# A change to a kernel

A Trainium2 kernel in Tile for eight cores. Each change is traced through the code before it is run; then its result is given, and at the end why.

## The inputs

From the reference program:

~~~python
D_MODEL = 1024
BATCH = 1
SEQ = 2048
DEPTH = 1
MIX_WIDTH = D_MODEL
GLA_WIDTH = MIX_WIDTH // 2
GMLP_WIDTH = MIX_WIDTH - GLA_WIDTH
GLA_HEADS = 4
GLA_DV = GLA_WIDTH // GLA_HEADS
GLA_DK = GLA_DV // 2
GLA_KEY_WIDTH = GLA_HEADS * GLA_DK
GLA_LOWRANK = 16
GLA_TAU = 16.0
GLA_CHUNK = 64
GMLP_GROUPS = 4
GMLP_GROUP_DIM = GMLP_WIDTH // GMLP_GROUPS
GMLP_CHUNK = 128
D_FF = int(math.ceil(8 * D_MODEL / 3 / 256) * 256)
EPS = 1e-6
PROJ_SIZES = [GLA_KEY_WIDTH, GLA_KEY_WIDTH, GLA_WIDTH, GLA_WIDTH,
              GLA_LOWRANK, GLA_LOWRANK, 2 * GMLP_WIDTH]
PROJ_WIDTH = sum(PROJ_SIZES)
PROJ_SPLITS = [int(v) for v in np.cumsum(PROJ_SIZES)[:-1]]
kernel_name = "hybrid_gla_gmlp_encoder_block"
_first_inputs = setup_float32
_narrow_inputs = setup_float32
~~~

The reference program's inputs, by name, type and shape, before any split over the cores:

~~~text
x: bfloat16 [1, 2048, 1024]
norm1_g: bfloat16 [1, 1024]
w_in: bfloat16 [1, 1024, 2592]
w_decay_f: bfloat16 [1, 16, 256]
b_decay_f: bfloat16 [1, 256]
w_decay_b: bfloat16 [1, 16, 256]
b_decay_b: bfloat16 [1, 256]
gla_norm_g: bfloat16 [1, 512]
gmlp_ln_g: bfloat16 [1, 512]
gmlp_ln_b: bfloat16 [1, 512]
w_spatial: bfloat16 [1, 4, 128, 128]
b_spatial: bfloat16 [1, 4, 128]
w_out: bfloat16 [1, 1024, 1024]
norm2_g: bfloat16 [1, 1024]
w_gate: bfloat16 [1, 1024, 2816]
w_up: bfloat16 [1, 1024, 2816]
w_down: bfloat16 [1, 2816, 1024]
final_norm_g: bfloat16 [1024]
~~~

## The kernel

This version passes the check below. Lines that stand in the diff are not repeated here, as marked.

~~~python
# ... lines 1 to 4 stand in the diff
    get_dma_mask_from_physical,
    logical_to_physical_core_id,
# ... lines 7 to 16 stand in the diff
    m = np.zeros((8, 2, 8, 8), np.float32)
    v = np.zeros((8, 2, 8), np.float32)
    for r in range(8):
        for j in range(8):
            v[r, 0, j] = j < r
            v[r, 1, j] = j > r
            for i in range(8):
# ... lines 24 to 29 stand in the diff
    x = ins["x"]
# ... lines 31 to 39 stand in the diff
        rot = es.enter_context(tc.sbuf_pool(name="rot", bufs=3))
        ga_cm = tc.sbuf_pool(name="ga", bufs=1)
        ga = ga_cm.__enter__()
        ps = es.enter_context(tc.psum_pool(name="ps", bufs=6))
        psh = es.enter_context(tc.psum_pool(name="psh", bufs=2))
# ... lines 45 to 53 stand in the diff
            sy.dma_start(
                out=t[:], in_=w[:, c0 : c0 + 256].rearrange("(k p) n -> p k n", p=128)
            )
            return t
        def load_wide(w, k0, c0, nk=4, nn=512):
            t = wp.tile([128, nk, nn], BF, name="w")
            sy.dma_start(
                out=t[:],
                in_=w[k0 * 128 : (k0 + nk) * 128, c0 : c0 + nn].rearrange(
                    "(k p) n -> p k n", p=128
                ),
            )
# ... lines 66 to 84 stand in the diff
        pool.dma_start(out=wsp[:], in_=ins["w_spatial"][0].rearrange("g i j -> i g j"))
        bsp = cst.tile([1, 512], BF, name="bsp")
        pool.dma_start(out=bsp[:], in_=ins["b_spatial"][:, :, :].rearrange("l g i -> l (g i)"))
# ... lines 88 to 94 stand in the diff
        w_out = ins["w_out"][0]
# ... lines 96 to 313 stand in the diff
            for t in range(2):
                pe.matmul(sp[:, t * 128 : (t + 1) * 128], vn[:, t, g * 128 : (g + 1) * 128],
                          wspT[:, g, :], start=True, stop=True)
            sb = rot.tile([128, 2, 128], BF, name="sb")
            dve.scalar_tensor_tensor(sb[:], sp[:].rearrange("p (t i) -> p t i", t=2),
                                     gvt[:, 20 + g : 21 + g],
# ... lines 320 to 441 stand in the diff
        cc = es.enter_context(
# ... lines 443 to 481 stand in the diff
                    for r in range(1, 8):
                        sp_ = logical_to_physical_core_id(arm.logical + r, arm.node_id_4, trn_type="TRN2")
                        masks.append(bin(get_dma_mask_from_physical(sp_, arm.pa.phys)).count("1"))
                    sy.dma_start(out=out[0, t * 128 : (t + 1) * 128, :], in_=res[t][:])
                    cc.wait_entry_barrier(synchronizes=[rcv[t][:]])
                    cc.wait_inc(cc.sems[t], sum(masks), acquire=[rcv[t][:]])
                    for r in range(1, 8):
                        sy.dma_start(out=out[0, r * 256 + t * 128 : r * 256 + (t + 1) * 128, :],
                                     in_=rcv[t][:, r, :])
                else:
                    dst = logical_to_physical_core_id(arm.logical - rank, arm.node_id_4, trn_type="TRN2")
                    pa = PhysicalAddress.from_phys(dst, node_id=arm.node_id_4)
                    cc.remote_dma(rcv[t][:, rank, :], res[t][:], remote_sem=cc.sems[t],
                                  pid=pa.pnc, routing_id=pa.rid,
                                  dma_engine_mask=get_dma_mask_from_physical(arm.pa.phys, dst))
~~~

## The check

Each version is built for the chip and then run in the instruction-level simulator with its race detector on. The run must end, and the outputs must be finite and agree with the reference within bounds. A version can fail by a data race, a semaphore race, a deadlock, NaN or inf, wrong values, a read of memory that it has not written, or a refusal by the build. The simulator fills memory that was never written with NaN and refuses most reads of bytes that still belong to an earlier tile. Tile gives a tile its slot at its first write; tiles of one tag take their slots in the order in which the code first writes them, while other ready work may be reordered; a deadlock over slots is found when the kernel is built.

## Change 1, to the kernel above

~~~diff
--- before.py
+++ after.py
@@ -1,4 +1,6 @@
 import numpy as np
+import ml_dtypes
+from contextlib import ExitStack
 from concourse import bass, mybir
 from concourse.libnrt import (
     PhysicalAddress,
@@ -7,10 +9,12 @@
 )
 BF = mybir.dt.bfloat16
 F32 = mybir.dt.float32
+U16 = mybir.dt.uint16
 ACT = mybir.ActivationFunctionType
 ALU = mybir.AluOpType
+ENG = mybir.EngineType
 EPS = 1e-6
-NW = 21
+NW = 26
 def input_shard_spec():
     return {"x": (None, ("core_a", "core_b", "hbm"), None)}
 def _core_tables():
@@ -24,6 +28,29 @@
                 m[r, 0, j, i] = j < i < r
                 m[r, 1, j, i] = r < i < j
     return np.concatenate([m.reshape(8, 128), v.reshape(8, 16)], axis=1)
+def _constants():
+    s = np.arange(128)[:, None]
+    t = np.arange(128)[None, :]
+    ident = (s == t) * 1.0
+    mf = (s <= t) * 1.0 - (s <= 63)
+    mb = (s >= t) * 1.0 - (s >= 64)
+    kf = (s <= t) * 1.0
+    kb = (s >= t) * 1.0
+    one = np.ones(128)
+    ex = np.zeros((128, 2, 2, 8))
+    cm = [(s[:, 0] <= 63) * 1.0, (s[:, 0] >= 64) * 1.0]
+    for d in range(2):
+        near, far = (0, 1) if d == 0 else (1, 0)
+        ex[:, near, d, near] += cm[d]
+        ex[:, far, d, far] += cm[d]
+        ex[:, near, d, far] += one
+        ex[:, near, d, 2 + near] += one - cm[d]
+        ex[:, far, d, 2 + near] += one
+        ex[:, far, d, 2 + far] += one - cm[d]
+        ex[:, near, d, 4] += one - cm[d]
+        ex[:, far, d, 4] += cm[d]
+        ex[:, :, d, 5] = 1.0
+    return np.concatenate([ident, mf, mb, kf, kb, ex.reshape(128, 32)], axis=1).astype(ml_dtypes.bfloat16)
 def kernel(tc, ins, outs):
     nc = tc.nc
     out = outs[0]
@@ -31,9 +58,10 @@
     sy, act, dve, pe, pool = nc.sync, nc.scalar, nc.vector, nc.tensor, nc.gpsimd
     groups = [list(range(8))]
     table = nc.inline_tensor(_core_tables(), name="core_tables")
+    consts = nc.inline_tensor(_constants(), name="consts")
     pid = nc.gpsimd.partition_id()
-    from contextlib import ExitStack
     with ExitStack() as es:
+        es.enter_context(tc.manual_schedule(engines={ENG.PE, ENG.Activation, ENG.DVE}))
         cst = es.enter_context(tc.sbuf_pool(name="cst", bufs=1))
         wp = es.enter_context(tc.sbuf_pool(name="wp", bufs=NW))
         wk = es.enter_context(tc.sbuf_pool(name="wk", bufs=1))
@@ -45,9 +73,16 @@
         def P(shape=(128, 512), dtype=F32, hold=False):
             pl = psh if hold else ps
             return pl.tile(list(shape), dtype, name="hold" if hold else "mm")
+        act.preload_act_table_set("natural_log_exp_and_others")
         xs = wk.tile([128, 2, 1024], BF, name="xs")
-        for t in range(2):
-            sy.dma_start(out=xs[:, t, :], in_=x[0, t * 128 : (t + 1) * 128, :])
+        cb = cst.tile([128, 672], BF, name="cb")
+        gv_rows = cst.tile([24, 128], BF, name="gv_rows")
+        wdec = cst.tile([33, 512], BF, name="wdec")
+        dve.memset(wdec[:], 0.0)
+        sy.dma_start(out=xs[:, 0, :], in_=x[0, 0:128, :])
+        act.dma_start(out=xs[:, 1, :], in_=x[0, 128:256, :])
+        sy.dma_start(out=cb[:], in_=consts[:, :])
+        act.dma_start(out=gv_rows[0:8, :], in_=ins["norm1_g"][:, :].rearrange("l (k p) -> (l k) p", p=128))
         w_in = ins["w_in"][0]
         def load_cols(w, c0):
             t = wp.tile([128, 8, 256], BF, name="w")
@@ -66,19 +101,16 @@
             return t
         wlr = cst.tile([128, 8, 32], BF, name="wlr")
         sy.dma_start(out=wlr[:], in_=w_in[:, 1536:1568].rearrange("(k p) n -> p k n", p=128))
-        wq = load_cols(w_in, 0)
+        act.dma_start(out=wdec[0:16, 0:256], in_=ins["w_decay_f"][0])
+        act.dma_start(out=wdec[16:32, 256:512], in_=ins["w_decay_b"][0])
+        act.dma_start(out=wdec[32:33, 0:256], in_=ins["b_decay_f"][:, :])
+        act.dma_start(out=wdec[32:33, 256:512], in_=ins["b_decay_b"][:, :])
         wkk = load_cols(w_in, 256)
-        gv_rows = cst.tile([24, 128], BF, name="gv_rows")
-        pool.dma_start(out=gv_rows[0:8, :], in_=ins["norm1_g"][:, :].rearrange("l (k p) -> (l k) p", p=128))
         pool.dma_start(out=gv_rows[8:16, :], in_=ins["norm2_g"][:, :].rearrange("l (k p) -> (l k) p", p=128))
         pool.dma_start(out=gv_rows[16:20, :], in_=ins["gla_norm_g"][:, :].rearrange("l (k p) -> (l k) p", p=128))
         pool.dma_start(out=gv_rows[20:24, :], in_=ins["gmlp_ln_g"][:, :].rearrange("l (k p) -> (l k) p", p=128))
-        wdec = cst.tile([33, 512], BF, name="wdec")
-        dve.memset(wdec[:], 0.0)
-        pool.dma_start(out=wdec[0:16, 0:256], in_=ins["w_decay_f"][0])
-        pool.dma_start(out=wdec[16:32, 256:512], in_=ins["w_decay_b"][0])
-        pool.dma_start(out=wdec[32:33, 0:256], in_=ins["b_decay_f"][:, :])
-        pool.dma_start(out=wdec[32:33, 256:512], in_=ins["b_decay_b"][:, :])
+        wv = [load_wide(w_in, 4 * h, 512) for h in range(2)]
+        wq = load_cols(w_in, 0)
         tab = cst.tile([128, 144], F32, name="tab")
         pool.dma_start(out=tab[:], in_=table[bass.ds(pid, 1), :].to_broadcast([128, 144]))
         wsp = cst.tile([128, 4, 128], BF, name="wsp")
@@ -88,7 +120,6 @@
         lnb = cst.tile([128, 512], BF, name="lnb")
         pool.dma_start(out=lnb[:], in_=ins["gmlp_ln_b"][:, :].to_broadcast([128, 512]))
         gfin = cst.tile([128, 1024], BF, name="gfin")
-        wv = [load_wide(w_in, 4 * h, 512) for h in range(2)]
         wgv = [load_wide(w_in, 4 * h, 2080) for h in range(2)]
         wgu = [load_cols(w_in, 1568 + 256 * h) for h in range(2)]
         whg = [load_cols(w_in, 1024 + 256 * h) for h in range(2)]
@@ -96,218 +127,238 @@
         wo = {}
         for c in (2, 3, 0, 1):
             wo[c] = load_wide(w_out, 2 * c, 0, nk=2, nn=1024)
-        ident = cst.tile([128, 128], BF, name="ident")
-        pool.memset(ident[:], 1.0)
-        pool.affine_select(out=ident[:], in_=ident[:], compare_op=ALU.is_equal, fill=0.0,
-                           base=0, pattern=[[-1, 128]], channel_multiplier=1)
-        msk = cst.tile([128, 2, 128], BF, name="msk")
-        pool.memset(msk[:], 1.0)
-        pool.affine_select(out=msk[:, 0, :], in_=msk[:, 0, :], compare_op=ALU.is_ge, fill=0.0,
-                           base=0, pattern=[[1, 128]], channel_multiplier=-1)
-        pool.affine_select(out=msk[:, 1, :], in_=msk[:, 1, :], compare_op=ALU.is_ge, fill=0.0,
-                           base=0, pattern=[[-1, 128]], channel_multiplier=1)
+        ident = cb[:, 0:128]
+        dmat = [cb[:, 128:256], cb[:, 256:384]]
+        msk = cb[:, 384:640].rearrange("p (d t) -> p d t", d=2)
+        excol = cb[:, 640:672].rearrange("p (n d c) -> p n d c", n=2, d=2)
         onesb = cst.tile([128, 128], BF, name="onesb")
         dve.memset(onesb[:], 1.0)
-        rst = cst.tile([128, 512], F32, name="rst")
-        dve.memset(rst[:], 1.0)
-        dve.memset(rst[:].rearrange("p (n t) -> p n t", t=128)[:, :, 0:1], 0.0)
         epst = cst.tile([128, 1], F32, name="epst")
         dve.memset(epst[:], EPS)
+        mh = cst.tile([128, 1], F32, name="mh")
+        dve.memset(mh[:], -0.5)
         lrT = cst.tile([33, 256], BF, name="lrT")
         dve.memset(lrT[32:33, :], 1.0)
         junk = wk.tile([128, 1024], BF, name="junk")
-        junk2 = ga.tile([128, 1024], BF, name="junk2")
-        ss1 = wk.tile([128, 2], F32, name="ss1")
-        act.activation(junk[:], xs[:, 0, :], ACT.Square, accum_out=ss1[:, 0:1])
-        dve.scalar_tensor_tensor(junk2[:], xs[:, 1, :], 1.0, xs[:, 1, :], ALU.mult, ALU.mult,
-                                 accum_out=ss1[:, 1:2])
+        junk2 = wk.tile([128, 1024], BF, name="junk2")
+        def sumsq_act(dst, src, cs):
+            act.activation(junk[:, cs], src, ACT.Square, accum_out=dst)
+        def sumsq_dve(dst, src, cs):
+            dve.scalar_tensor_tensor(junk2[:, cs], src, 1.0, src, ALU.mult, ALU.mult, accum_out=dst)
+        lo, hi = slice(0, 512), slice(512, 1024)
+        ss1 = wk.tile([128, 2, 2], F32, name="ss1")
         rs1 = wk.tile([128, 2], F32, name="rs1")
-        act.activation(rs1[:], ss1[:], ACT.Sqrt, bias=epst[:], scale=1.0 / 1024)
-        dve.reciprocal(rs1[:], rs1[:])
         dg1 = wk.tile([128, 2, 128], BF, name="dg1")
         for t in range(2):
-            dve.tensor_scalar(dg1[:, t, :], ident[:], rs1[:, t : t + 1], None, ALU.mult)
-        gvt_ps = P((128, 24), BF)
-        pe.transpose(gvt_ps[:], gv_rows[:], ident[0:24, 0:24])
-        gvt = cst.tile([128, 24], F32, name="gvt")
-        dve.tensor_copy(gvt[:], gvt_ps[:])
+            sumsq_act(ss1[:, t, 0:1], xs[:, t, lo], lo)
+            sumsq_dve(ss1[:, t, 1:2], xs[:, t, hi], hi)
+        def rstd(dst, s2, diag):
+            dve.tensor_add(dst, s2[:, 0:1], s2[:, 1:2])
+            act.activation(dst, dst, ACT.Ln, bias=epst[:], scale=1.0 / 1024)
+            act.activation(dst, dst, ACT.Exp, scale=-0.5)
+            dve.tensor_scalar(diag, ident, dst, None, ALU.mult)
+        for t in range(2):
+            rstd(rs1[:, t : t + 1], ss1[:, t, :], dg1[:, t, :])
+        g1_ps = P((128, 8), BF)
+        pe.transpose(g1_ps[:], gv_rows[0:8, :], ident[0:8, 0:8])
+        g1 = cst.tile([128, 8], F32, name="g1")
+        dve.tensor_copy(g1[:], g1_ps[:])
         hT = ga.tile([128, 8, 256], BF, name="hT")
-        def transposed(dst, src, diag, gcol):
-            for k2 in range(4):
-                pt = P((128, 2, 256))
-                for kk in range(2):
-                    k = 2 * k2 + kk
-                    for t in range(2):
-                        pe.matmul(pt[:, kk, t * 128 : (t + 1) * 128],
-                                  src[:, t, k * 128 : (k + 1) * 128], diag[:, t, :],
-                                  start=True, stop=True)
-                k = 2 * k2
-                act.mul(dst[:, k, :], pt[:, 0, :], gvt[:, gcol + k : gcol + k + 1])
-                dve.tensor_scalar(dst[:, k + 1, :], pt[:, 1, :], gvt[:, gcol + k + 1 : gcol + k + 2],
-                                  None, ALU.mult)
-        transposed(hT, xs, dg1, 0)
+        pts = [P((128, 2, 256)) for _ in range(4)]
+        for t in range(2):
+            for k in range(8):
+                pe.matmul(pts[k // 2][:, k % 2, t * 128 : (t + 1) * 128],
+                          xs[:, t, k * 128 : (k + 1) * 128], dg1[:, t, :], start=True, stop=True)
+        for k in range(8):
+            if (k // 2) % 2 == 0:
+                act.mul(hT[:, k, :], pts[k // 2][:, k % 2, :], g1[:, k : k + 1])
+            else:
+                dve.tensor_scalar(hT[:, k, :], pts[k // 2][:, k % 2, :], g1[:, k : k + 1], None, ALU.mult)
+        def fm(pt, w, h):
+            for k in range(8):
+                pe.matmul(pt[:, h, :], w[:, k, h * 128 : (h + 1) * 128], hT[:, k, :],
+                          start=k == 0, stop=k == 7)
+        def tm(w2, t):
+            pt = P()
+            for k in range(8):
+                pe.matmul(pt[:], hT[:, k, t * 128 : (t + 1) * 128], w2[k // 4][:, k % 4, :],
+                          start=k == 0, stop=k == 7)
+            return pt
         lr_ps = P((32, 256))
         for k in range(8):
             pe.matmul(lr_ps[:], wlr[:, k, :], hT[:, k, :], start=k == 0, stop=k == 7)
-        dve.tensor_copy(lrT[0:32, :], lr_ps[:])
-        z_ps = [P((128, 2, 256)) for _ in range(2)]
-        for dp in range(4):
-            pe.matmul(z_ps[dp // 2][:, dp % 2, :], wdec[:, dp * 128 : (dp + 1) * 128], lrT[:],
-                      start=True, stop=True)
-        def fm(w, src, m, n_k=8):
-            pt = P((128, 2, 256))
-            for h in range(2):
-                for k in range(8):
-                    pe.matmul(pt[:, h, :], w[:, k, h * 128 : (h + 1) * 128], src[:, k, :],
-                              start=k == 0, stop=k == 7)
-            return pt
-        q_ps = fm(wq, hT, 0)
-        k_ps = fm(wkk, hT, 0)
-        cum = ga.tile([128, 4, 256], F32, name="cum")
-        dif = ga.tile([128, 4, 256], F32, name="dif")
-        la = ga.tile([128, 4, 256], F32, name="la")
-        ab = ga.tile([128, 4, 256], F32, name="ab")
-        for d in range(2):
-            sl = slice(2 * d, 2 * d + 2)
-            zf = z_ps[d][:]
-            act.activation(ab[:, sl, :], zf, ACT.Abs)
-            act.activation(ab[:, sl, :], ab[:, sl, :], ACT.Exp, scale=-1.0)
-            act.activation(ab[:, sl, :], ab[:, sl, :], ACT.Ln, bias=1.0)
-            dve.scalar_tensor_tensor(la[:, sl, :], zf, 0.0, ab[:, sl, :], ALU.min, ALU.subtract)
-            la2 = la[:, sl, :].rearrange("p a t -> p (a t)")
-            cu2 = cum[:, sl, :].rearrange("p a t -> p (a t)")
-            if d == 0:
-                dve.tensor_tensor_scan(cu2, rst[:], la2, 0.0, ALU.mult, ALU.add)
-            else:
-                dve.tensor_tensor_scan(cu2[:, ::-1], rst[:], la2[:, ::-1], 0.0, ALU.mult, ALU.add)
-        c4 = cum[:].rearrange("p a (n t) -> p (a n) t", t=128)
-        d4 = dif[:].rearrange("p a (n t) -> p (a n) t", t=128)
-        for d in range(2):
-            m = 63 if d == 0 else 64
-            dve.tensor_sub(d4[:, 4 * d : 4 * d + 4, :], c4[:, 4 * d : 4 * d + 4, :],
-                           c4[:, 4 * d : 4 * d + 4, m : m + 1].to_broadcast([128, 4, 128]))
-        e1 = ga.tile([128, 4, 256], BF, name="e1")
-        e2 = ga.tile([128, 4, 256], BF, name="e2")
-        for d in range(2):
-            sl = slice(2 * d, 2 * d + 2)
-            act.activation(e2[:, sl, :], dif[:, sl, :], ACT.Exp, scale=-1.0 / 16)
-        for d in range(2):
-            sl = slice(2 * d, 2 * d + 2)
-            act.activation(e1[:, sl, :], dif[:, sl, :], ACT.Exp, scale=1.0 / 16)
-        ca = cum[:].rearrange("p (d r) (n t) -> p d r n t", d=2, t=128)
-        aa = ga.tile([128, 2, 2, 6], F32, name="aa")
-        ea = ga.tile([128, 2, 2, 6], F32, name="ea")
-        btot = ga.tile([128, 4], F32, name="btot")
-        for d in range(2):
-            mid, end = (63, 127) if d == 0 else (64, 0)
-            near, far = (0, 1) if d == 0 else (1, 0)
-            cm = ca[:, d, :, :, mid]
-            ce = ca[:, d, :, :, end]
-            a = aa[:, d, :, :]
-            pool.tensor_copy(a[:, :, 0:2], cm)
-            pool.tensor_sub(a[:, :, 2:4], ce, cm)
-            pool.tensor_copy(a[:, :, 4:5], cm[:, :, far : far + 1])
-            pool.tensor_copy(a[:, :, 5:6], a[:, :, 2 + near : 3 + near])
-            pool.tensor_add(a[:, :, far : far + 1], a[:, :, far : far + 1], ce[:, :, near : near + 1])
-            pool.tensor_add(a[:, :, 2 + near : 3 + near], a[:, :, 2 + near : 3 + near],
-                            ce[:, :, far : far + 1])
-            pool.tensor_add(btot[:, 2 * d : 2 * d + 2], ce[:, :, 0], ce[:, :, 1])
-        act.activation(ea[:], aa[:], ACT.Exp, scale=1.0 / 16)
-        qt = ga.tile([128, 4, 256], BF, name="qt")
-        kt = ga.tile([128, 4, 256], BF, name="kt")
-        qc = ga.tile([128, 4, 256], BF, name="qc")
-        kc = ga.tile([128, 4, 256], BF, name="kc")
-        qx = ga.tile([128, 4, 128], BF, name="qx")
-        kx = ga.tile([128, 4, 128], BF, name="kx")
-        for dp in range(4):
-            d, r = dp // 2, dp % 2
-            dve.tensor_tensor(kt[:, dp, :], k_ps[:, r, :], e2[:, dp, :], ALU.mult)
+        act.copy(lrT[0:32, :], lr_ps[:])
+        k_ps = P((128, 2, 256))
+        fm(k_ps, wkk, 0)
+        z_ps = []
+        for n in range(2):
+            zt = P()
+            pe.matmul(zt[:], lrT[:, n * 128 : (n + 1) * 128], wdec[:], start=True, stop=True)
+            z_ps.append(zt)
+        fm(k_ps, wkk, 1)
+        ab = ga.tile([128, 2, 512], F32, name="ab")
+        la = ga.tile([128, 2, 512], BF, name="la")
+        for n in range(2):
+            act.activation(ab[:, n, :], z_ps[n][:], ACT.Abs)
+        for n in range(2):
+            act.activation(ab[:, n, :], ab[:, n, :], ACT.Exp, scale=-1.0)
+        for n in range(2):
+            act.activation(ab[:, n, :], ab[:, n, :], ACT.Ln, bias=1.0)
+            dve.scalar_tensor_tensor(la[:, n, :], z_ps[n][:], 0.0, ab[:, n, :], ALU.min, ALU.subtract)
+        v_sb = ga.tile([128, 2, 512], BF, name="v_sb")
+        v_ps0 = tm(wv, 0)
+        q_ps = P((128, 2, 256), hold=True)
+        fm(q_ps, wq, 0)
+        xp_ps = P((128, 4, 8))
+        cum = []
+        for n in range(2):
+            ct = P((128, 4, 128))
+            for dp in range(4):
+                pe.matmul(ct[:, dp, :], la[:, n, dp * 128 : (dp + 1) * 128], dmat[dp // 2], start=True, stop=True)
+            cum.append(ct)
+        for dp in range(4):
             for n in range(2):
-                ts = slice(n * 128, (n + 1) * 128)
-                dve.tensor_scalar(kc[:, dp, ts], kt[:, dp, ts], ea[:, d, r, 2 + n : 3 + n], None, ALU.mult)
-        for dp in range(4):
-            d, r = dp // 2, dp % 2
-            near, far = (0, 1) if d == 0 else (1, 0)
-            dve.scalar_tensor_tensor(qt[:, dp, :], q_ps[:, r, :], 0.125, e1[:, dp, :], ALU.mult, ALU.mult)
-            for n in range(2):
-                ts = slice(n * 128, (n + 1) * 128)
-                dve.tensor_scalar(qc[:, dp, ts], qt[:, dp, ts], ea[:, d, r, n : n + 1], None, ALU.mult)
-            dve.tensor_scalar(qx[:, dp, :], qt[:, dp, far * 128 : (far + 1) * 128],
-                              ea[:, d, r, 4:5], None, ALU.mult)
-            dve.tensor_scalar(kx[:, dp, :], kt[:, dp, near * 128 : (near + 1) * 128],
-                              ea[:, d, r, 5:6], None, ALU.mult)
-        def tm(w2, src):
-            res = []
-            for t in range(2):
-                pt = P((128, 512))
-                for k in range(8):
-                    pe.matmul(pt[:], src[:, k, t * 128 : (t + 1) * 128], w2[k // 4][:, k % 4, :],
-                              start=k == 0, stop=k == 7)
-                res.append(pt)
-            return res
-        v_sb = ga.tile([128, 2, 512], BF, name="v_sb")
-        for t, pt in enumerate(tm(wv, hT)):
-            act.copy(v_sb[:, t, :], pt[:])
-        kct_ps = P((128, 2, 4, 128), BF)
-        for n in range(2):
+                pe.matmul(xp_ps[:, dp, 0:6], la[:, n, dp * 128 : (dp + 1) * 128], excol[:, n, dp // 2, 0:6],
+                          start=n == 0, stop=n == 1)
+        fm(q_ps, wq, 1)
+        e1 = ga.tile([128, 2, 512], BF, name="e1")
+        e2 = ga.tile([128, 2, 512], BF, name="e2")
+        ea = ga.tile([128, 4, 5], F32, name="ea")
+        kt = ga.tile([128, 2, 4, 128], BF, name="kt")
+        qt = ga.tile([128, 2, 4, 128], BF, name="qt")
+        ex0 = ga.tile([128, 8], U16, name="ex0")
+        ev0 = ga.tile([128, 8, 8], U16, name="ev0")
+        ex = ga.tile([128, 512], U16, name="ex")
+        ev = ga.tile([128, 8, 512], U16, name="ev")
+        def both_dirs(p, n):
+            return p[:, :, n * 128 : (n + 1) * 128].rearrange("p (o r) t -> p o r t", o=1).to_broadcast([128, 2, 2, 128])
+        def four(a):
+            return a.rearrange("p (d r t) -> p d r t", d=2, r=2)
+        for n in range(2):
+            act.activation(e2[:, n, :], cum[n][:].rearrange("p a t -> p (a t)"), ACT.Exp, scale=-1.0 / 16)
+        dve.tensor_copy(ex0[:].bitcast(F32), xp_ps[:, :, 5:6].rearrange("p a o -> p (a o)"))
+        act.activation(ea[:], xp_ps[:, :, 0:5], ACT.Exp, scale=1.0 / 16)
+        for n in range(2):
+            dve.tensor_tensor(kt[:, n].rearrange("p (d r) t -> p d r t", d=2), both_dirs(k_ps, n),
+                              four(e2[:, n, :]), ALU.mult)
+        act.copy(v_sb[:, 0, :], v_ps0[:])
+        for n in range(2):
+            act.activation(e1[:, n, :], cum[n][:].rearrange("p a t -> p (a t)"), ACT.Exp, scale=1.0 / 16)
+        v_ps1 = tm(wv, 1)
+        act.copy(v_sb[:, 1, :], v_ps1[:])
+        kct = ga.tile([128, 2, 4, 128], BF, name="kct")
+        for n in range(2):
+            kp = P((128, 4, 128), BF)
             for dp in range(4):
-                pe.transpose(kct_ps[:, n, dp, :], kc[:, dp, n * 128 : (n + 1) * 128], ident[:])
-        kct = ga.tile([128, 2, 4, 128], BF, name="kct")
-        dve.tensor_copy(kct[:], kct_ps[:])
-        ex = ga.tile([128, 520], mybir.dt.uint16, name="ex")
-        ev = ga.tile([128, 8, 520], mybir.dt.uint16, name="ev")
-        for d in range(2):
-            st = P((128, 2, 256))
-            for r in range(2):
-                dp = 2 * d + r
-                for n in range(2):
-                    pe.matmul(st[:, r, :], kct[:, n, dp, :], v_sb[:, n, r * 256 : (r + 1) * 256],
-                              start=n == 0, stop=n == 1)
-            e3 = ex[:, 0:512].bitcast(BF).rearrange("p (a v) -> p a v", v=128)
-            dve.tensor_copy(e3[0:64, 2 * d : 2 * d + 2, :], st[0:64, :, 0:128])
-            act.copy(e3[64:128, 2 * d : 2 * d + 2, :], st[64:128, :, 128:256])
-        pool.tensor_copy(ex[:, 512:520].bitcast(F32), btot[:])
-        with tc.collective(replica_groups=groups, sems=1, shared_outs=[ev[:]]) as cc:
-            inc = cc.remote_dma_broadcast_einops(ev[:], ex[:], remote_sem=cc.sems[0],
+                pe.transpose(kp[:, dp, :], kt[:, n, dp, :], ident)
+            dve.tensor_copy(kct[:, n], kp[:])
+        st = []
+        for n in range(2):
+            s_ = P((128, 4, 128))
+            for dp in range(4):
+                for hp in range(2):
+                    h = 2 * (dp % 2) + hp
+                    pe.matmul(s_[hp * 64 : hp * 64 + 64, dp, :], kct[:, n, dp, hp * 64 : hp * 64 + 64],
+                              v_sb[:, n, h * 128 : (h + 1) * 128], start=True, stop=True)
+            st.append(s_)
+        sx = ga.tile([128, 4, 128], F32, name="sx")
+        s0 = ga.tile([128, 4, 128], F32, name="s0")
+        e3 = ex[:].bitcast(BF).rearrange("p (a v) -> p a v", v=128)
+        for dp in range(4):
+            act.mul(s0[:, dp, :], st[0][:, dp, :], ea[:, dp, 2:3])
+            dve.scalar_tensor_tensor(e3[:, dp, :], st[1][:, dp, :], ea[:, dp, 3:4], s0[:, dp, :], ALU.mult, ALU.add)
+        for n in range(2):
+            dve.scalar_tensor_tensor(qt[:, n].rearrange("p (d r) t -> p d r t", d=2), both_dirs(q_ps, n), 0.125,
+                                     four(e1[:, n, :]), ALU.mult, ALU.mult)
+        for dp in range(4):
+            act.mul(sx[:, dp, :], st[dp // 2][:, dp, :], ea[:, dp, 4:5])
+        with tc.collective(replica_groups=groups, sems=2, shared_outs=[ev0[:], ev[:]]) as cc:
+            inc = cc.remote_dma_broadcast_einops(ev0[:], ex0[:], remote_sem=cc.sems[0],
                                                  repeat="R p f -> S p R f")
-            cc.wait_inc(cc.sems[0], inc, acquire=[ev[:]])
+            cc.wait_inc(cc.sems[0], inc, acquire=[ev0[:]])
+            inc = cc.remote_dma_broadcast_einops(ev[:], ex[:], remote_sem=cc.sems[1],
+                                                 repeat="R p f -> S p R f")
+            cc.wait_inc(cc.sems[1], inc, acquire=[ev[:]])
+        gv_ps = [tm(wgv, t) for t in range(2)]
+        g2_ps = P((128, 24), BF)
+        pe.transpose(g2_ps[:], gv_rows[:], ident[0:24, 0:24])
+        gvt = cst.tile([128, 24], F32, name="gvt")
+        dve.tensor_copy(gvt[:], g2_ps[:])
         wspT_ps = P((128, 4, 128), BF)
         for g in range(4):
-            pe.transpose(wspT_ps[:, g, :], wsp[:, g, :], ident[:])
+            pe.transpose(wspT_ps[:, g, :], wsp[:, g, :], ident)
         wspT = cst.tile([128, 4, 128], BF, name="wspT")
         dve.tensor_copy(wspT[:], wspT_ps[:])
+        vn = ga.tile([128, 2, 512], BF, name="vn")
+        for t in range(2):
+            z = rot.tile([128, 512], F32, name="zg")
+            act.activation(z[:], gv_ps[t][:], ACT.Gelu)
+            bs = rot.tile([128, 6], F32, name="bs")
+            dve.bn_stats(bs[:], z[:])
+            ba = rot.tile([128, 2], F32, name="ba")
+            dve.bn_aggr(ba[:], bs[:])
+            rv = rot.tile([128, 1], F32, name="rv")
+            pool.tensor_scalar(rv[:], ba[:, 1:2], EPS, None, ALU.add)
+            pool.tensor_tensor(rv[:], rv[:], mh[:], ALU.pow)
+            pool.tensor_scalar(vn[:, t, :], z[:], ba[:, 0:1], rv[:], ALU.subtract, ALU.mult)
+        pr = {}
+        for n in range(2):
+            scs = [P((128, 2, 2, 128)) for _ in range(2)]
+            for d in range(2):
+                for r in range(2):
+                    for hp in range(2):
+                        pp = slice(hp * 64, hp * 64 + 64)
+                        dp = 2 * d + r
+                        pe.matmul(scs[hp][:, d, r, :], kt[pp, n, dp, :], qt[pp, n, dp, :], start=True, stop=True)
+            for hp in range(2):
+                p_ = ga.tile([128, 2, 2, 128], BF, name=f"pr{n}{hp}")
+                dve.tensor_tensor(p_[:], scs[hp][:],
+                                  msk.rearrange("p d (o t) -> p d o t", o=1).to_broadcast([128, 2, 2, 128]), ALU.mult)
+                pr[n, hp] = p_
+        uT = ga.tile([128, 4, 256], BF, name="uT")
+        for h in range(2):
+            pt = P((128, 2, 256))
+            for i in range(2):
+                fm(pt, wgu[h], i)
+            act.activation(uT[:, 2 * h : 2 * h + 2, :], pt[:], ACT.Gelu)
         q_g = P((128, 4, 128))
         for g in range(4):
             pe.matmul(q_g[:, g, :], lnb[:, g * 128 : (g + 1) * 128], wspT[:, g, :], start=True, stop=False)
             pe.matmul(q_g[:, g, :], onesb[0:1, :], bsp[:, g * 128 : (g + 1) * 128], start=False, stop=True)
         qg = cst.tile([128, 4, 128], F32, name="qg")
         dve.tensor_copy(qg[:], q_g[:])
-        vn = ga.tile([128, 2, 512], BF, name="vn")
-        for t, pt in enumerate(tm(wgv, hT)):
-            z = rot.tile([128, 512], F32, name="zg")
-            act.activation(z[:], pt[:], ACT.Gelu)
-            bs = rot.tile([128, 6], F32, name="bs")
-            dve.bn_stats(bs[:], z[:])
-            ba = rot.tile([128, 2], F32, name="ba")
-            dve.bn_aggr(ba[:], bs[:])
-            rv = rot.tile([128, 1], F32, name="rv")
-            pool.tensor_scalar(rv[:], ba[:, 1:2], EPS, None, ALU.add)
-            mh = rot.tile([128, 1], F32, name="mh")
-            pool.memset(mh[:], -0.5)
-            pool.tensor_tensor(rv[:], rv[:], mh[:], ALU.pow)
-            dve.tensor_scalar(vn[:, t, :], z[:], ba[:, 0:1], rv[:], ALU.subtract, ALU.mult)
-        uT = ga.tile([128, 4, 256], BF, name="uT")
+        evb = ev0[:].bitcast(F32)
+        wt = ga.tile([128, 4, 8, 8], F32, name="wt")
+        wj = ga.tile([128, 4, 8], F32, name="wj")
+        dgj = ga.tile([128, 4, 8, 128], BF, name="dgj")
+        for dp in range(4):
+            d = dp // 2
+            dve.tensor_tensor(
+                wt[:, dp, :, :],
+                evb[:, :, dp : dp + 1].rearrange("p i o -> p o i").to_broadcast([128, 8, 8]),
+                tab[:, d * 64 : (d + 1) * 64].rearrange("p (j i) -> p j i", i=8), ALU.mult)
+        dve.reduce_sum(wj[:], wt[:], axis=mybir.AxisListType.X)
+        sg = ga.tile([128, 4, 256], BF, name="sg")
+        hg_ps = []
         for h in range(2):
-            pt = fm(wgu[h], hT, 0)
-            act.activation(uT[:, 2 * h : 2 * h + 2, :], pt[:], ACT.Gelu)
-        sg = ga.tile([128, 4, 256], BF, name="sg")
-        for h in range(2):
-            pt = fm(whg[h], hT, 0)
+            pt = P((128, 2, 256))
+            for i in range(2):
+                fm(pt, whg[h], i)
+            hg_ps.append(pt)
             for r in range(2):
                 sr = rot.tile([128, 256], BF, name="sr")
                 act.activation(sr[:], pt[:, r, :], ACT.Silu)
                 pool.tensor_scalar(sg[:, 2 * h + r, :], sr[:], gvt[:, 16 + 2 * h + r : 17 + 2 * h + r],
                                    None, ALU.mult)
+        act.preload_act_table_set("natural_log_exp_and_others")
+        act.activation(wj[:], wj[:], ACT.Exp, scale=1.0 / 16)
+        for d in range(2):
+            dve.tensor_tensor(wj[:, 2 * d : 2 * d + 2, :], wj[:, 2 * d : 2 * d + 2, :],
+                              tab[:, 128 + 8 * d : 136 + 8 * d].rearrange("p (o j) -> p o j", o=1).to_broadcast([128, 2, 8]),
+                              ALU.mult)
+        for dp in range(4):
+            dve.tensor_tensor(dgj[:, dp], ident.rearrange("p (o t) -> p o t", o=1).to_broadcast([128, 8, 128]),
+                              wj[:, dp, :].rearrange("p (j o) -> p j o", o=1).to_broadcast([128, 8, 128]), ALU.mult)
         yT = wk.tile([128, 8, 256], BF, name="yT")
         for g in range(4):
             sp = P((128, 256))
@@ -320,122 +371,92 @@
                                      qg[:, g : g + 1, :].to_broadcast([128, 2, 128]),
                                      ALU.mult, ALU.add)
             dve.tensor_tensor(yT[:, 4 + g, :], sb[:].rearrange("p t i -> p (t i)"), uT[:, g, :], ALU.mult)
-        pr = {}
-        for n in range(2):
-            ts = slice(n * 128, (n + 1) * 128)
-            scs = [P((128, 2, 2, 128)) for _ in range(2)]
-            for d in range(2):
-                for r in range(2):
-                    for hp in range(2):
-                        pp = slice(hp * 64, hp * 64 + 64)
-                        dp = 2 * d + r
-                        pe.matmul(scs[hp][:, d, r, :], kt[pp, dp, ts], qt[pp, dp, ts], start=True, stop=True)
-            for hp in range(2):
-                p_ = ga.tile([128, 2, 2, 128], BF, name=f"pr{n}{hp}")
-                for d in range(2):
-                    dve.tensor_tensor(p_[:, d], scs[hp][:, d], msk[:, d : d + 1, :].to_broadcast([128, 2, 128]),
-                                      ALU.mult)
-                pr[n, hp] = p_
-        scs = [P((128, 2, 2, 128)) for _ in range(2)]
-        for d in range(2):
-            for r in range(2):
-                for hp in range(2):
-                    pp = slice(hp * 64, hp * 64 + 64)
-                    dp = 2 * d + r
-                    pe.matmul(scs[hp][:, d, r, :], kx[pp, dp, :], qx[pp, dp, :], start=True, stop=True)
-        for hp in range(2):
-            p_ = ga.tile([128, 2, 2, 128], BF, name=f"prx{hp}")
-            act.copy(p_[:], scs[hp][:])
-            pr["x", hp] = p_
+        wg = ins["w_gate"][0]
+        wu = ins["w_up"][0]
+        wd = ins["w_down"][0]
         oT = [P((128, 2, 256), hold=True) for _ in range(2)]
-        def o_of(h):
-            return oT[h % 2][:, h // 2, :]
-        evb = ev[:, :, 512:520].bitcast(F32)
-        wt = ga.tile([128, 4, 8, 8], F32, name="wt")
-        for dp in range(4):
-            d = dp // 2
-            dve.tensor_tensor(
-                wt[:, dp, :, :],
-                evb[:, :, dp : dp + 1].rearrange("p i o -> p o i").to_broadcast([128, 8, 8]),
-                tab[:, d * 64 : (d + 1) * 64].rearrange("p (j i) -> p j i", i=8), ALU.mult)
-        wj = ga.tile([128, 4, 8], F32, name="wj")
-        dve.reduce_sum(wj[:], wt[:], axis=mybir.AxisListType.X)
-        act.activation(wj[:], wj[:], ACT.Exp, scale=1.0 / 16)
-        for d in range(2):
-            dve.tensor_tensor(wj[:, 2 * d : 2 * d + 2, :], wj[:, 2 * d : 2 * d + 2, :],
-                              tab[:, 128 + 8 * d : 136 + 8 * d].rearrange("p (o j) -> p o j", o=1).to_broadcast([128, 2, 8]),
-                              ALU.mult)
-        sin_ps = P((128, 512))
-        for j in range(8):
-            ej = rot.tile([128, 4, 128], BF, name="ej")
-            for dp in range(4):
-                src = ev[:, j, dp * 128 : (dp + 1) * 128].bitcast(BF)
-                if dp == 3:
-                    act.mul(ej[:, dp, :], src, wj[:, dp, j : j + 1])
-                else:
-                    dve.tensor_scalar(ej[:, dp, :], src, wj[:, dp, j : j + 1], None, ALU.mult)
-            pe.matmul(sin_ps[:], ident[:], ej[:].rearrange("p a v -> p (a v)"), start=j == 0, stop=j == 7)
-        sin = ga.tile([128, 4, 128], BF, name="sin")
-        dve.tensor_copy(sin[:], sin_ps[:].rearrange("p (a v) -> p a v", v=128))
         for h in range(4):
-            o = o_of(h)
+            o = oT[h % 2][:, h // 2, :]
             vs = slice(h * 128, (h + 1) * 128)
-            first = True
             for n in range(2):
                 for d in range(2):
                     pe.matmul(o[:, n * 128 : (n + 1) * 128], v_sb[:, n, vs], pr[n, h % 2][:, d, h // 2, :],
                               start=(h < 2 and n == 0 and d == 0), stop=False)
-                d = 0 if n == 1 else 1
-                pe.matmul(o[:, n * 128 : (n + 1) * 128], v_sb[:, 1 - n, vs], pr["x", h % 2][:, d, h // 2, :],
-                          start=False, stop=False)
-        for r in range(2):
-            for d in range(2):
+        sin_ps = P((128, 4, 128))
+        for dp in range(4):
+            for j in range(8):
+                pe.matmul(sin_ps[:, dp, :], dgj[:, dp, j, :], ev[:, j, dp * 128 : (dp + 1) * 128].bitcast(BF),
+                          start=j == 0, stop=j == 7)
+        sin = ga.tile([128, 2, 4, 128], BF, name="sin")
+        for dp in range(4):
+            near, far = (0, 1) if dp < 2 else (1, 0)
+            act.mul(sin[:, near, dp, :], sin_ps[:, dp, :], ea[:, dp, near : near + 1])
+            dve.scalar_tensor_tensor(sin[:, far, dp, :], sin_ps[:, dp, :], ea[:, dp, far : far + 1], sx[:, dp, :],
+                                     ALU.mult, ALU.add)
+        wo_ps = {}
+        def wout(part, t, hf):
+            if part == 1:
+                wo_ps[t, hf] = P()
+            pt = wo_ps[t, hf]
+            for kk in range(4):
+                k = 4 * part + kk
+                pe.matmul(pt[:], yT[:, k, t * 128 : (t + 1) * 128], wo[k // 2][:, k % 2, hf * 512 : (hf + 1) * 512],
+                          start=(part == 1 and kk == 0), stop=(part == 0 and kk == 3))
+        wout(1, 0, 0)
+        for d in range(2):
+            for r in range(2):
                 dp = 2 * d + r
-                for hp in range(2):
-                    pp = slice(hp * 64, hp * 64 + 64)
-                    pe.matmul(oT[hp][:, r, :], sin[pp, dp, :], qc[pp, dp, :], start=False, stop=(d == 1 and r == 1))
-        osq = ga.tile([128, 4, 256], BF, name="osq")
-        rb = ga.tile([128, 4, 256], F32, name="rb")
-        rbb = ga.tile([128, 4, 256], BF, name="rbb")
-        on = ga.tile([128, 4, 256], BF, name="on")
+                for n in range(2):
+                    for hp in range(2):
+                        pp = slice(hp * 64, hp * 64 + 64)
+                        pe.matmul(oT[hp][:, r, n * 128 : (n + 1) * 128], sin[pp, n, dp, :], qt[pp, n, dp, :],
+                                  start=False, stop=(d == 1 and r == 1 and n == 1))
+        wout(1, 0, 1)
+        osq = ga.tile([128, 2, 512], BF, name="osq")
+        rb = ga.tile([128, 2, 512], F32, name="rb")
+        rbb = ga.tile([128, 2, 512], BF, name="rbb")
+        on = ga.tile([128, 2, 512], BF, name="on")
+        ssp = []
         for i in range(2):
-            sl = slice(i, 4, 2)
-            act.activation(osq[:, sl, :], oT[i][:], ACT.Square)
-            ssp = P((128, 2, 256))
-            pe.matmul(ssp[:], onesb[:], osq[:, sl, :], start=True, stop=True)
-            act.activation(rb[:, sl, :], ssp[:], ACT.Ln, bias=epst[:], scale=1.0 / 128)
-            act.activation(rbb[:, sl, :], rb[:, sl, :], ACT.Exp, scale=-0.5)
-            dve.tensor_tensor(on[:, sl, :], oT[i][:], rbb[:, sl, :], ALU.mult)
-            dve.tensor_tensor(yT[:, sl, :], on[:, sl, :], sg[:, sl, :], ALU.mult)
-        wg = ins["w_gate"][0]
-        wu = ins["w_up"][0]
-        wd = ins["w_down"][0]
+            act.activation(osq[:, i, :], oT[i][:].rearrange("p r t -> p (r t)"), ACT.Square)
+            sp = P()
+            pe.matmul(sp[:], onesb[:], osq[:, i, :], start=True, stop=True)
+            ssp.append(sp)
+        for i in range(2):
+            act.activation(rb[:, i, :], ssp[i][:], ACT.Ln, bias=epst[:], scale=1.0 / 128)
+            act.activation(rbb[:, i, :], rb[:, i, :], ACT.Exp, scale=-0.5)
+            dve.tensor_tensor(on[:, i, :], oT[i][:].rearrange("p r t -> p (r t)"), rbb[:, i, :], ALU.mult)
+            dve.tensor_tensor(yT[:, i:4:2, :], on[:, i, :].rearrange("p (r t) -> p r t", r=2), sg[:, i:4:2, :], ALU.mult)
+        for hf in range(2):
+            wout(1, 1, hf)
         x2 = wk.tile([128, 2, 1024], BF, name="x2")
-        ss2 = wk.tile([128, 2], F32, name="ss2")
+        ss2 = wk.tile([128, 2, 2], F32, name="ss2")
         dg2 = wk.tile([128, 2, 128], BF, name="dg2")
         rs2 = wk.tile([128, 2], F32, name="rs2")
-        wo_ps = {}
-        for part in (1, 0):
-            for t in range(2):
-                for hf in range(2):
-                    if part == 1:
-                        wo_ps[t, hf] = P((128, 512))
-                    pt = wo_ps[t, hf]
-                    for kk in range(4):
-                        k = 4 * part + kk
-                        pe.matmul(pt[:], yT[:, k, t * 128 : (t + 1) * 128],
-                                  wo[k // 2][:, k % 2, hf * 512 : (hf + 1) * 512],
-                                  start=(part == 1 and kk == 0), stop=(part == 0 and kk == 3))
-        for t in range(2):
+        h2T = wk.tile([128, 8, 256], BF, name="h2T")
+        def residual(t):
             for hf in range(2):
+                wout(0, t, hf)
                 cs = slice(hf * 512, (hf + 1) * 512)
                 dve.tensor_tensor(x2[:, t, cs], wo_ps[t, hf][:], xs[:, t, cs], ALU.add)
-            act.activation(junk[:], x2[:, t, :], ACT.Square, accum_out=ss2[:, t : t + 1])
-            act.activation(rs2[:, t : t + 1], ss2[:, t : t + 1], ACT.Ln, bias=epst[:], scale=1.0 / 1024)
-            act.activation(rs2[:, t : t + 1], rs2[:, t : t + 1], ACT.Exp, scale=-0.5)
-            dve.tensor_scalar(dg2[:, t, :], ident[:], rs2[:, t : t + 1], None, ALU.mult)
-        h2T = wk.tile([128, 8, 256], BF, name="h2T")
-        transposed(h2T, x2, dg2, 8)
+                (sumsq_act if hf == 0 else sumsq_dve)(ss2[:, t, hf : hf + 1], x2[:, t, cs], cs)
+            rstd(rs2[:, t : t + 1], ss2[:, t, :], dg2[:, t, :])
+        def transposes(t):
+            for k4 in range(2):
+                pt = P((128, 4, 128))
+                for kk in range(4):
+                    k = 4 * k4 + kk
+                    pe.matmul(pt[:, kk, :], x2[:, t, k * 128 : (k + 1) * 128], dg2[:, t, :], start=True, stop=True)
+                for kk in range(4):
+                    k = 4 * k4 + kk
+                    dst = h2T[:, k, t * 128 : (t + 1) * 128]
+                    if k4 == 0:
+                        act.mul(dst, pt[:, kk, :], gvt[:, 8 + k : 9 + k])
+                    else:
+                        dve.tensor_scalar(dst, pt[:, kk, :], gvt[:, 8 + k : 9 + k], None, ALU.mult)
+        residual(0)
+        residual(1)
+        transposes(0)
         ga_cm.__exit__(None, None, None)
         fb = es.enter_context(tc.sbuf_pool(name="fb", bufs=1, reuse_waits="tile"))
         rcv = [fb.tile([128, 8, 1024], BF, name=f"rcv{t}") for t in range(2)]
@@ -443,39 +464,51 @@
             tc.collective(replica_groups=groups, sems=2, shared_outs=[rcv[0][:], rcv[1][:]])
         )
         aT = fb.tile([128, 22, 256], BF, name="aT")
+        def gate_up(cg, cu, c, h, ts):
+            pt = P((128, 2, 256))
+            for i, w in enumerate((cg, cu)):
+                for k in range(8):
+                    pe.matmul(pt[:, i, ts], w[:, k, h * 128 : (h + 1) * 128], h2T[:, k, ts],
+                              start=k == 0, stop=k == 7)
+            sgl = rot.tile([128, 256], BF, name="sgl")
+            act.activation(sgl[:, ts], pt[:, 0, ts], ACT.Silu)
+            dve.tensor_tensor(aT[:, 2 * c + h, ts], pt[:, 1, ts], sgl[:, ts], ALU.mult)
         for c in range(11):
             cg = load_cols(wg, 256 * c)
             cu = load_cols(wu, 256 * c)
-            for h in range(2):
-                pt = P((128, 2, 256))
-                for i, w in enumerate((cg, cu)):
-                    for k in range(8):
-                        pe.matmul(pt[:, i, :], w[:, k, h * 128 : (h + 1) * 128], h2T[:, k, :],
-                                  start=k == 0, stop=k == 7)
-                sgl = rot.tile([128, 256], BF, name="sgl")
-                act.activation(sgl[:], pt[:, 0, :], ACT.Silu)
-                dve.tensor_tensor(aT[:, 2 * c + h, :], pt[:, 1, :], sgl[:], ALU.mult)
+            if c == 0:
+                for t in range(2):
+                    if t == 1:
+                        transposes(1)
+                    for h in range(2):
+                        gate_up(cg, cu, c, h, slice(t * 128, (t + 1) * 128))
+            else:
+                for h in range(2):
+                    gate_up(cg, cu, c, h, slice(0, 256))
         wdc = [load_wide(wd, 2 * c, 0, nk=2, nn=1024) for c in range(11)]
         sy.dma_start(out=gfin[:], in_=ins["final_norm_g"][:].rearrange("(o n) -> o n", o=1).to_broadcast([128, 1024]))
-        ss3 = wk.tile([128, 2], F32, name="ss3")
         ssh = wk.tile([128, 2, 2], F32, name="ssh")
         rs3 = wk.tile([128, 2], F32, name="rs3")
         res = [fb.tile([128, 1024], BF, name=f"res{t}") for t in range(2)]
         for t in range(2):
             x3 = fb.tile([128, 1024], F32, name=f"x3{t}")
+            r3 = rs3[:, t : t + 1]
             for hf in range(2):
                 cs = slice(hf * 512, (hf + 1) * 512)
-                pt = P((128, 512))
+                pt = P()
                 for k in range(22):
                     pe.matmul(pt[:], aT[:, k, t * 128 : (t + 1) * 128],
                               wdc[k // 2][:, k % 2, cs], start=k == 0, stop=k == 21)
                 dve.tensor_tensor(x3[:, cs], pt[:], x2[:, t, cs], ALU.add)
-                act.activation(junk[:, cs], x3[:, cs], ACT.Square, accum_out=ssh[:, t, hf : hf + 1])
-            dve.tensor_add(ss3[:, t : t + 1], ssh[:, t, 0:1], ssh[:, t, 1:2])
-            act.activation(rs3[:, t : t + 1], ss3[:, t : t + 1], ACT.Sqrt, bias=epst[:], scale=1.0 / 1024)
-            dve.reciprocal(rs3[:, t : t + 1], rs3[:, t : t + 1])
-            dve.scalar_tensor_tensor(res[t][:], x3[:], rs3[:, t : t + 1], gfin[:], ALU.mult, ALU.mult)
-            for arm in tc.SwitchCoreId([mybir.EngineType.Pool, mybir.EngineType.SP], n=128):
+                sumsq_act(ssh[:, t, hf : hf + 1], x3[:, cs], cs)
+                if hf == 0:
+                    dve.tensor_tensor(x3[:, cs], x3[:, cs], gfin[:, cs], ALU.mult)
+            pool.tensor_tensor(r3, ssh[:, t, 0:1], ssh[:, t, 1:2], ALU.add)
+            pool.tensor_scalar(r3, r3, 1.0 / 1024, EPS, ALU.mult, ALU.add)
+            pool.tensor_tensor(r3, r3, mh[:], ALU.pow)
+            dve.scalar_tensor_tensor(res[t][:, hi], x3[:, hi], r3, gfin[:, hi], ALU.mult, ALU.mult)
+            act.mul(res[t][:, lo], x3[:, lo], r3)
+            for arm in tc.SwitchCoreId([ENG.Pool, ENG.SP], n=128):
                 rank = arm.logical % 8
                 if rank == 0:
                     masks = []
~~~

### Trace

**Step 1. Hunks in order.**
- Imports, `U16`, `ENG`; `NW` 21 to 26, so pool `wp` has five more slots of tag `w`.
- `_constants()`: a [128, 672] bf16 DRAM table holding identity, two difference matrices, two masks and `ex`.
- `manual_schedule` for PE, Activation and DVE; `ExitStack` moves to the top.
- Loads spread over the `sy`, `act` and `pool` queues; new `cb`; `wdec` and `gv_rows` move.
- `ident`, `msk` become views of `cb`; `rst` goes; `mh` enters `cst`; `junk2` moves to `wk`.
- Gating becomes token-major; the scan becomes matmuls `cum` and `xp_ps`; `kc`, `qc`, `kx`, `qx` go; `s0`, `sx`, `dgj`, `ex0`, `ev0` come.
- The collective has two semaphores and two broadcasts.
- GMLP and scores move earlier; `ej` goes; `sin` gains a chunk axis.
- `wout`, `residual`, `transposes` and `gate_up` split the tail by token half; the last normalisation uses Pool `pow`.

**Step 2. Constant table.** Width is 5·128 + 32 = 672, matching `cb`. `mf` gives the prefix sum minus the sum to 63, `mb` the suffix sum minus the sum from 64: the old `dif` with mid 63 and 64. For d = 0, near is 0. Column 0 is cm of chunk 0; column 1 is cm of chunk 1 plus all of chunk 0; column 2 is (1−cm) of chunk 0 plus all of chunk 1; column 3 is (1−cm) of chunk 1; column 5 is the total. These are the old `aa` and `btot`. Column 4 joins the near mid to the far mid, which replaces `kx` and `qx` through `sx`. The algebra holds.

**Step 3. Does a PSUM group lose its partial sum?** `xp_ps` runs n = 0 with `start`, then n = 1, for each dp before the next dp, so a later clear meets only finished groups. Columns 6 and 7 are unwritten, but the reads are `0:5` and `5:6`. `sin_ps` finishes j = 0..7 for each dp in the same way. In `oT`, `start=(h < 2 and n == 0 and d == 0)` clears each bank once; heads 2 and 3 find clear bits and overwrite, as the Trainium skill's PSUM page describes. The groups close.

**Step 4. Do the row tiles collide?** Scores with K = 64 go to `scs[hp]`, and the state products to `oT[hp]`, so the two row tiles use separate banks. `s_[hp * 64 : hp * 64 + 64, dp, :]` contracts all 128 rows and changes only the column tile. Nothing meets there.

**Step 5. Does in-order issue deadlock on six `mm` slots?** Live tiles by program order: the four `pts` plus `g1_ps`, whose copy is already issued; then `k_ps`, `z0`, `z1` make three. After `la`, there are `k_ps`, `v_ps0`, `xp_ps`, `cum0`, `cum1`, which is five. `ea`, `kt`, `v_sb` and `e1` release these before `v_ps1`. Later, `st` holds two until `sx`. At the tail, two `wo_ps` and two `ssp` make four, and then four `wo_ps`. Tag `hold`: `q_ps`, `oT[0]`, then `oT[1]` after the `qt` reads of `q_ps`, which precede it. At most five are live at once.

**Step 6. First reads.** `gv_rows[0:8, :]` is loaded before `g1_ps`, and the remaining rows before `g2_ps`. `wdec` is zeroed before its four DMAs. `ex0` is written whole, 16 bytes, from column 5. `evb` is [128, 8, 4], and `dp` indexes its last axis. `mh` is written by `dve.memset(mh[:], -0.5)`. No read precedes its writer.

**Step 7. Operands.** Each Vector instruction has at most one PSUM tensor: `la` has `z_ps`, `e3` has `st[1]`, and `sin` has `sin_ps`. The Pool operations take only SBUF. Both broadcasts issue on every core before that core waits on each semaphore, and each semaphore serves one broadcast. The internals of the collective and of `preload_act_table_set` are not printed.

**Step 8. Does the larger `wp` still fit?** Every weight tile is 4096 bytes per partition: 8·256·2, 4·512·2 or 2·1024·2. Small tiles are padded to 32.
- `wp`: 26·4096 = 106496.
- `cst`: wlr 512, cb 1344, gv_rows 256, wdec 1024, tab 576, wsp 1024, bsp 1024, lnb 1024, gfin 2048, onesb 256, epst and mh 64, lrT 512, g1 32, gvt 96, wspT 1024, qg 2048 = 12864.
- `wk`: xs 4096, junk and junk2 4096, yT 4096, x2 4096, h2T 4096, dg1 and dg2 1024, six small tiles 192 = 21696.
- `rot`: (zg 2048 + sr, sb, sgl 1536 + three small 96)·3 = 11040.
- `ga`: hT, ab, rb 12288; la, v_sb, e1, e2, kt, qt, kct, sx, s0, vn, uT, sg, sin, osq, rbb, on 16·2048 = 32768; ev and dgj 16384; four `pr` 4096; ex and wt 2048; ea, ex0, ev0, wj 384 = 67968.

The sum is 220064 bytes. `fb` opens after `ga` closes and needs about 56320, so it is not the peak.

**Step 9. Check of that count against the passing version.** There, `wp` is 86016, `cst` 14272 (with `rst`, `ident`, `msk`), `wk` about 19600, `rot` 14208 (with `ej`) and `ga` about 75250: near 209340. The Trainium skill's SBUF page gives 224 KiB less 16 KiB of descriptor scratch, about 208 KiB or 212992 bytes. The old total fits with about 3.6 KiB left, less than one more weight slot. The new total exceeds the limit by 7072 bytes. The removals, less the new tiles, save nearly 10 KiB, while the five slots cost 20480. All of these pools are open together until `ga_cm.__exit__`, so no reuse closes the gap.

**Step 10. Tail.** `residual` writes `x2` and `dg2` before `transposes` reads them. `transposes(1)` precedes the second-half `gate_up`. In the final norm, `sumsq_act` reads `x3` before the multiplication by `gfin`. No fault shows.

**Step 11. Weighing.** The dataflow, slots and PSUM groups hold on the printed lines. The one finding is space: `NW = 26` beside `ga` is expected to exceed the usable SBUF, and the build would meet that before any run. The doubt is whether the builder reserves the full 16 KiB scratch, since 220064 is still below the physical 229376. The forecast is a refusal for lack of space.

Verdict before the run: the build refuses it (chance of passing: 36 in 100).

### Result

The version was refused by the build.

~~~text
AssertionError: scalar_tensor_tensor: in0 lowers to [[512, 128], [0, 2], [256, 2], [1, 128]], which has 3 free dimensions of more than one element; the compiler back end takes at most two besides the partition dimension (contiguous dimensions merge: slice or rearrange the operand so that they do, or issue one scalar_tensor_tensor per outer index) (the compiler back end: "ScalarTensorTensor instruction requires 2D or 3D inputs")
~~~

## Trying a fix

The message says that the `in0` of a `scalar_tensor_tensor` keeps three free dimensions of more than one element, where two are allowed. Its pattern is that of `both_dirs(q_ps, n)`: 128 partitions; step 0, count 2 for the directions; step 256, count 2 for `r`; step 1, count 128 for the tokens. The slice takes 128 of every 256 tokens, so the last two dimensions cannot merge, and the broadcast cannot merge with either. Change 1 set this off in the `qt` instruction, where the old code issued one per `dp`. A repair that keeps `scalar_tensor_tensor` has to drop one dimension. Issuing one instruction for each direction removes the broadcast and keeps the chunk-major `qt`. The `kt` line uses the same pattern in `tensor_tensor`, stands earlier and was not refused. The other printed `scalar_tensor_tensor` operands have at most two free dimensions.

~~~diff
--- before.py
+++ after.py
@@ -269,6 +269,9 @@
             dve.scalar_tensor_tensor(e3[:, dp, :], st[1][:, dp, :], ea[:, dp, 3:4], s0[:, dp, :], ALU.mult, ALU.add)
         for n in range(2):
-            dve.scalar_tensor_tensor(qt[:, n].rearrange("p (d r) t -> p d r t", d=2), both_dirs(q_ps, n), 0.125,
-                                     four(e1[:, n, :]), ALU.mult, ALU.mult)
+            for d in range(2):
+                dve.scalar_tensor_tensor(qt[:, n, 2 * d : 2 * d + 2, :],
+                                         q_ps[:, :, n * 128 : (n + 1) * 128], 0.125,
+                                         e1[:, n, d * 256 : (d + 1) * 256].rearrange("p (r t) -> p r t", r=2),
+                                         ALU.mult, ALU.mult)
         for dp in range(4):
             act.mul(sx[:, dp, :], st[dp // 2][:, dp, :], ea[:, dp, 4:5])
~~~

Each of the four instructions now reads `q_ps` with two free dimensions, 2 by 128, and the matching halves of `e1` and `qt` cover the same 256 elements, so the values stay. No tile or PSUM slot is added. The open risk is a fault that the early refusal hid, above all the total of 220064 bytes with `NW = 26`, if the full 16 KiB of scratch is reserved. The message says nothing of space, so `NW` stays. Chance of passing: 66 in 100.

The patched version was refused by the build.

~~~text
ValueError: Not enough space for pool "ga" with 66.375 kb per partition, max_allocated=0 in MemoryType.SB. There was 59.3125 kb per partition left
Pool allocated at kernel.py:70
~~~

### A second try, on top of the first

The first try's fault is gone: the build passes the operand patterns and now meets the one that they hid, the space fault of trace steps 8 and 9. Pool `ga` asks for 66.375 kb, which is 67968 bytes, exactly the sum counted in step 8. The room left is 59.3125 kb, or 60736 bytes, so 7232 are missing. Pools `cst`, `wp`, `wk` and `rot` are open beside `ga`, and `wp` holds 26 tiles of 4096 bytes. Change 1 raised `NW` from 21 to 26, adding 20480 bytes, more than its removed tiles free once the new tiles are counted. A repair must return at least 7232 bytes. One slot gives 4096 and falls short; two give 8192. `NW = 24` keeps three of the added slots and every new tile, while sharing tiles inside `ga` would add waits between unrelated steps.

~~~diff
--- before.py
+++ after.py
@@ -15,5 +15,5 @@
 ENG = mybir.EngineType
 EPS = 1e-6
-NW = 26
+NW = 24
 def input_shard_spec():
     return {"x": (None, ("core_a", "core_b", "hbm"), None)}
~~~

With 8192 bytes returned, 68928 are left for `ga` against 67968, so 960 remain. `fb` with about 56320 bytes opens after `ga` closes and fits. Fewer slots only delay loads: 14 weight tiles precede the `wg` and `wu` pairs, those are consumed in load order, and the last 11 stay live together, below 24. No slot deadlock is expected. What remains open is a race or wrong value in the rewritten dataflow, which neither build has reached. Chance of passing: 77 in 100.

The patched version passed the check.

The pass confirms that both refusals are gone and that 24 slots of `w` bring no slot deadlock; the patched version was not run on a chip. The patches cure both faults. They give up two of the five added weight slots and the single `qt` instruction per chunk. Space could instead come from `ga`, where `rb` could take over `ab`, and `osq` and `rbb` could take over `la` and `e2`, tiles dead by then; that was not run.

## Why change 1 failed

The deciding rule is in the first message: `scalar_tensor_tensor` takes at most two free dimensions besides the partition dimension, after contiguous ones merge. Before the change, `qt` was built per `dp` from `q_ps[:, r, :]`, which has one free dimension.

The second rule is that pools open together must fit in usable SBUF, about 208 KiB per partition after the descriptor scratch. Before the change, 21 weight slots left room for `ga`.

On a chip. The build refuses this version, so no program exists and nothing reaches a chip.

The trace in hindsight. The verdict was right, but the first refusal came from a cause that no step names. Step 7 tested "at most one PSUM tensor" but never counted the free dimensions of `both_dirs(q_ps, n)`. Step 11 is false in "The forecast is a refusal for lack of space": the first refusal was over the operand's dimensions.

Steps 8 and 9 found the second fault, which the first had hidden. The `ga` sum of step 8 matches the second message, and the 16 KiB reserve that step 11 doubted is in effect taken. The limit is slightly tighter than step 9 has it: 152096 bytes for the other pools plus 60736 left make 212832, 160 below 212992, so the shortfall is 7232 and not 7072. With `NW = 24` the total is 211872, which is 960 under.

To carry over. When per-slice `scalar_tensor_tensor` calls are fused into one with a broadcast axis, write out each operand's step and count list, merge contiguous dimensions, and check that at most two free dimensions remain, even where a neighbouring `tensor_tensor` takes the same shape. Keep a space finding too: a refusal over a shape can hide it.
